# A change to a kernel

A Trainium2 kernel in raw Bass. Each change is traced through the code before it is run; then its result is given, and at the end why.

## The inputs

From the reference program:

~~~python
D_MODEL = 1024
BATCH = 1
SEQ = 512
DEPTH = 1
GRID_W = 64
CTX_LEN = 256
SSD_EXPAND = 2
D_INNER = SSD_EXPAND * D_MODEL
SSD_HEADDIM = 64
SSD_HEADS = D_INNER // SSD_HEADDIM
SSD_GROUPS = 4
SSD_STATE = 128
SSD_CONV = 5
SSD_CHUNK = 128
D_BC = SSD_GROUPS * SSD_STATE
D_XBC = D_INNER + 2 * D_BC
POOL_WINDOWS = (2, 4, 8, 16)
POOL_WIDTH = D_MODEL
POOL_GROUPS = len(POOL_WINDOWS)
POOL_GROUP_DIM = POOL_WIDTH // POOL_GROUPS
IN_SPLITS = (D_INNER, D_INNER + D_XBC, D_INNER + D_XBC + 2 * SSD_HEADS,
             D_INNER + D_XBC + 2 * SSD_HEADS + POOL_WIDTH)
IN_COLS = IN_SPLITS[-1] + 2 * D_MODEL
MOE_GROUPS = 4
MOE_EXPERTS_PER_GROUP = 8
MOE_EXPERTS = MOE_GROUPS * MOE_EXPERTS_PER_GROUP
MOE_TOP_K = 2
D_EXPERT = 512
MOE_BLOCK = 256
DEEPNORM_ALPHA = (2.0 * DEPTH) ** 0.25
DEEPNORM_BETA = (8.0 * DEPTH) ** -0.25
NORM_EPS = 1e-5
HEAD_DIM = 64
ATTN_HEADS = 8
ATTN_WIDTH = ATTN_HEADS * HEAD_DIM
ROPE_DIM = HEAD_DIM // 4
ROPE_THETA = 500000.0
HG_HEADS = 4
def setup_inputs(seed=0):
    out = dict(first_inputs(seed))
    for name, value in second_inputs(seed + 1).items():
        if name != "x":
            out[name + "_2"] = value
    return out
def setup_inputs(seed=0):
    import zlib
    import numpy as np
    out = dict(_drawn_inputs(seed))
    spreads = {}
    factors = {'ctx': 3.192,
     'conv_b': 4.468,
     'd_skip': 3.529,
     'b_router_group': 4.961,
     'b_router_expert': 6.749,
     'ffn1_norm_2': 5.463,
     'mix_norm_2': 3.493,
     'q_norm_2': 8.0,
     'k_norm_2': 8.0,
     'hg_out_norm_2': 7.486,
     'ffn2_norm_2': 7.761}
    for name, (base, spread) in spreads.items():
        noise = np.random.default_rng([zlib.crc32(name.encode()), seed]).standard_normal(out[name].shape)
        drawn = base * np.exp(spread * noise) if base else spread * noise
        out[name] = __import__('jax').numpy.asarray(drawn.astype(out[name].dtype))
    for name, factor in factors.items():
        out[name] = (out[name] * factor).astype(out[name].dtype)
    return out
~~~

## The kernel

This version passes the check below. Parts that the changes do not touch are left out, as marked.

~~~python
from contextlib import ExitStack
import numpy as np
import concourse.bass as bass
from concourse import mybir
F32 = mybir.dt.float32
FR = mybir.dt.float32r
I32 = mybir.dt.int32
U32 = mybir.dt.uint32
ALU = mybir.AluOpType
ACT = mybir.ActivationFunctionType
AX = mybir.AxisListType
ALPHA = 2.0 ** 0.25
# ... lines 13 to 61 left out
    def next(self, key=None):
        self.n += self.step
        if key is not None:
            self.at[key] = self.n
        return self.sem, self.step
    def mark(self, key):
        self.at[key] = self.n
    def when(self, key):
        return self.sem, self.counted.get(key, 1)
# ... lines 71 to 75 left out
    def wait_ge(self, sem, value):
        if value > self.passed.get(sem.name, 0):
            self.e.wait_ge(sem, value)
            self.passed[sem.name] = value
class Banks:
# ... lines 81 to 84 left out
    def take(self, pe, key):
        i, signal, done = self.free.pop(0)
        if signal is not None:
            pe.wait_ge(*signal.when(done))
        self.of[key] = i
        return self.banks[i]
    def give(self, key, signal, done):
        self.free.append((self.of[key], signal, done))
# ... lines 93 to 117 left out
        self.slot, self.before, self.half, self.half_before = [], [], [], []
        self.taken, self.done, self.lends, self.backs = {}, {}, [], []
# ... lines 120 to 168 left out
        self.pe_out, self.dve_out, self.act_out = pe_out, dve_out, act_out
# ... lines 170 to 172 left out
        self.n, self.key, self.hi, self.lo = n, key, hi, lo
class Weights:
    def __init__(self, nc, I, source, slots, halves, events, loads, w_hi, w_lo, pe_out):
        self.nc, self.I, self.source, self.slots, self.halves = nc, I, source, slots, halves
        self.loads, self.w_hi, self.w_lo, self.pe_out = loads, w_hi, w_lo, pe_out
# ... lines 178 to 182 left out
    def take(self, pe, *key, kind="split"):
        n = self.n
        self.n += 1
        self.events.append(("take", key, kind))
        slot, half = (self.plan.slot[n], self.plan.half[n]) if self.plan.keys else (0, 0)
        shape = resolve(self.I, key).shape
        w = shape[1] * shape[2]
        if kind == "raw":
            pe.wait_ge(*self.loads[slot].when(n))
            return Tile(n, key, self.raw(slot, shape), None)
        pe.wait_ge(*(self.w_hi if kind == "whole" else self.w_lo).when(n))
        return Tile(n, key, *(self.halves[:, half, j, 0:w].rearrange("p (a b) -> p a b", a=shape[1]) for j in range(2)))
    def done(self, tile):
        self.events.append(("done", tile.key, None))
        self.pe_out.mark(("used", tile.n))
# ... lines 198 to 238 left out
    def hi(self, act, *key, taken=False, itself=False):
        while self.hi_made < (self.upto(key) if itself else self.end(key, taken)):
            n = self.hi_made
            self.hi_made += 1
            if self.plan.keys[n][1] == "raw":
                continue
            hi, _lo, raw = self.views(n)
            act.wait_ge(*self.loads[self.plan.slot[n]].when(n))
            if self.plan.half_before[n] is not None:
                act.wait_ge(*self.pe_out.when(("used", self.plan.half_before[n])))
            self.nc.scalar.activation(hi, raw, ACT.Copy).then_inc(*self.w_hi.next(n))
    def lo(self, dve, *key, taken=False, itself=False):
        while self.lo_made < (self.upto(key) if itself else self.end(key, taken)):
            n = self.lo_made
            self.lo_made += 1
            if self.plan.keys[n][1] != "split":
                continue
            hi, lo, raw = self.views(n)
            dve.wait_ge(*self.w_hi.when(n))
            self.nc.vector.tensor_tensor(lo, raw, hi.bitcast(F32), ALU.subtract).then_inc(*self.w_lo.next(n))
def build(nc, I, outT, counted):
# ... lines 260 to 263 left out
    with ctx:
        def sem(name):
            return ctx.enter_context(nc.semaphore(name))
        def signal(name, step=1):
            made[name] = Signal(sem(name), counted.get(name, {}), step)
            return made[name]
        psum = Banks([ctx.enter_context(nc.psum_tensor(f"bank{i}", [128, 512], F32)) for i in range(8)],
                     counted.get("banks", {}))
        pe, dve, act, pool, sp = (Engine(e) for e in (nc.tensor, nc.vector, nc.scalar, nc.gpsimd, nc.sync))
        pe_out, dve_out, act_out, pool_out = (signal(n) for n in ("pe_out", "dve_out", "act_out", "pool_out"))
        w_hi, w_lo = signal("w_hi"), signal("w_lo")
        w_load = [signal(f"w_load{i}", 16) for i in range(NRAW)]
        w_early = [signal(f"w_early{i}", 16) for i in range(NMORE)]
        w_more = [signal(f"w_more{i}", 16) for i in range(NMORE)]
        params_in, consts_in, x_again, ctx_in = (signal(n, 16) for n in ("params_in", "consts_in", "x_again", "ctx_in"))
        sel_in = signal("sel_in", 16)
        x_in = [signal(f"x_in{i}", 16) for i in range(2)]
        spilled = [signal(f"spilled{i}", 16) for i in range(2)]
        z_in = [signal(f"z_in{i}", 16) for i in range(2)]
        yz_out = [signal(f"yz_out{i}", 16) for i in range(2)]
# ... lines 284 to 289 stand in the diff
        base = nc.sbuf_base - 4 * WORDS
        at = [0]
        def place(name, shape, dt=F32, off=None):
# ... lines 293 to 295 left out
            o_ = at[0] if off is None else off
            w = (w + 7) // 8 * 8
            if off is None:
# ... lines 299 to 301 left out
        cur = [0]
        def here(name, shape, dt=F32):
            w = 1
            for x in shape[1:]:
                w *= x
            t_ = place(name, shape, dt, off=cur[0])
            cur[0] += (w + 7) // 8 * 8
            return t_
        def phase(start):
            cur[0] = start
# ... lines 312 to 314 left out
        YZD = nc.dram_tensor("yz_scratch", (16, 128, 512), F32, kind="Internal").ap()
# ... lines 316 to 332 left out
        RA = place("RA", [128, 512])
        TMP = [place(f"tmp{i}", [128, 512]) for i in range(6)]
# ... lines 335 to 376 left out
        assert cur[0] <= W0 + 4096 + 8192
# ... lines 378 to 382 left out
        ZB = [SQ2, RA]
        phase(W1)
        ACC = here("ACC", [128, 8, 512])
        AT = cur[0]
        YL_ = here("YL_", [128, 8, 512], FR)
        YH = here("YH", [128, 8, 512], FR)
        phase(W0)
        UU = [[here(f"U{i}{p}", [128, 4, 256], FR) for p in "hl"] for i in range(2)]
        phase(AT)
# ... lines 392 to 400 stand in the diff
        rt = here("rt", [128, 4900])
        LGT = here("LGT", [36, 512])
        assert cur[0] <= AT + 8192
        phase(W1)
        XG = [here(f"XG{i}", [128, 1024]) for i in range(2)]
        XGh = [here(f"XGh{i}", [128, 8, 128], FR) for i in range(2)]
        XGl = [here(f"XGl{i}", [128, 8, 128], FR) for i in range(2)]
        YO = [here(f"YO{i}", [128, 1024]) for i in range(2)]
        GT = [here(f"GT{i}", [128, 512]) for i in range(2)]
        GTh = [here(f"GTh{i}", [128, 4, 128], FR) for i in range(2)]
        GTl = [here(f"GTl{i}", [128, 4, 128], FR) for i in range(2)]
        more = here("more", [128, NMORE, 1024])
        phase(W1)
        YI = here("YI", [128, 4, 2, 1024])
        phase(W1)
        FAh = here("FAh", [128, 11, 512], FR)
        FAl = here("FAl", [128, 11, 512], FR)
        phase(W1)
# ... lines 419 to 496 left out
        ring = Weights(nc, I, lambda k: resolve(I, k),
                       [raw[:, i, :] for i in range(NRAW)] + [early[:, i, :] for i in range(NMORE)]
                       + [more[:, i, :] for i in range(NMORE)], HLB, counted.get("tiles", []),
                       w_load + w_early + w_more, w_hi, w_lo, pe_out)
        def prod(bank, parts, start=True, stop=True, ready=None):
            n = len(parts)
            for i, (ah, al, bh, bl) in enumerate(parts):
                if ready:
                    pe.wait_ge(*ready[i])
                mm(bank, ah, bh, start=(start and i == 0), stop=False)
                mm(bank, ah, bl, start=False, stop=False)
                ins = mm(bank, al, bh, start=False, stop=(stop and i == n - 1))
            return ins
        def feature(bank, w, xh, xl, k0=0, n=8, **kw):
            return prod(bank, [(w.hi[:, k, :], w.lo[:, k, :], xh[:, k0 + k, :], xl[:, k0 + k, :]) for k in range(n)],
                        **kw)
# ... lines 513 to 542 left out
        def pe_first(q, half):
            ks = range(4 * half, 4 * half + 4)
# ... lines 545 to 587 left out
        def pe_fill():
            for name in ("wz", "wg"):
                for q in range(FIRST if name == "wz" else 0, 16):
                    w = ring.take(pe, name, q)
                    bank = psum.take(pe, (name, q))
                    for half in range(2):
                        ks = range(4 * half, 4 * half + 4)
# ... lines 595 to 613 left out
        def pe_turn(key, srcs, signal, ready=None):
            bank = psum.take(pe, key)
            if ready:
                pe.wait_ge(*ready)
# ... lines 618 to 643 left out
        def pe_scan(gap):
            w = ring.take(pe, "wdt", 0)
            bank, bank2 = psum.take(pe, "dt"), psum.take(pe, "dtc")
            prod(bank[0:64, :], [(w.hi[:, k, :], w.lo[:, k, :], HTh[:, k, :], HTl[:, k, :]) for k in range(8)],
                 ready=[dve_out.when(("ht", k)) for k in range(8)]).then_inc(*pe_out.next("dt"))
            psum.give("dt", act_out, "dt")
            prod(bank2[0:64, 0:256], [(w.hi[:, k, :], w.lo[:, k, :], HCh[:, k, :], HCl[:, k, :]) for k in range(8)],
                 ready=[dve_out.when(("hc", k)) for k in range(8)]).then_inc(*pe_out.next("dtc"))
# ... lines 652 to 694 left out
            for g in range(4):
                made = []
                for kind, xc in ORDER[g]:
# ... lines 698 to 700 left out
                    feature(bank[:, :], w, HTh, HTl).then_inc(*pe_out.next(("conv", xc)))
                    psum.give(("conv", xc), act_out, ("in", xc))
                    if kind != "c":
                        bank = psum.take(pe, ("convc", xc))
                        pe.wait_ge(*dve_out.when(("hc", 7)))
                        feature(bank[:, 0:256], w, HCh, HCl).then_inc(*pe_out.next(("convc", xc)))
# ... lines 707 to 727 left out
                for d in range(2):
                    bank = psum.take(pe, ("state", g, d))
                    pe.wait_ge(*dve_out.when(("xcw", g, d)))
                    pe.wait_ge(*dve_out.when(("turnc", 16 + g)))
# ... lines 732 to 735 left out
                for step in range(4):
# ... lines 737 to 756 left out
                    for d in range(2):
                        psum.give(("off", g, step, d), dve_out, ("tq", g, step, d))
# ... lines 759 to 775 left out
            return gating
        def pe_rms(name):
            bank = psum.take(pe, ("square", name))
# ... lines 779 to 792 stand in the diff
                    psum.give(("wa", n, c), dve_out if n else act_out, ("wa", n, c))
                if n == 0:
                    for _g in gating:
                        pass
                    bank = psum.take(pe, "yzsum")
# ... lines 798 to 803 stand in the diff
                    U = UU[g % 2]
                    ws = [ring.take(pe, "pm", g, a, kind="whole") for a in range(2)]
                    for j in range(2):
                        bank = psum.take(pe, ("pm", g, j))
# ... lines 808 to 812 left out
                                ins = mm(bank[:, a:b], U[p][:, i, cols(j)], ws[i // 2].hi[:, i % 2, a:b], start=first_,
                                         stop=(i == 3 and p == 1))
                        ins.then_inc(*pe_out.next(("pm", g, j)))
# ... lines 816 to 821 stand in the diff
                    if g % 2 == 0:
                        pw = ring.take(pe, "pw", 2 * g)
                    for m in range(2):
                        bank = psum.take(pe, ("pw", g, m))
                        kk = 2 * (g % 2)
                        pe.wait_ge(*dve_out.when(("pm", g, 1)))
                        prod(bank[:, :], [(pw.hi[:, kk + k, cols(m)], pw.lo[:, kk + k, cols(m)], D[0][:, k, :],
                                           D[1][:, k, :]) for k in range(2)]).then_inc(*pe_out.next(("pw", g, m)))
# ... lines 830 to 847 stand in the diff
                    raw_wr = ring.take(pe, "wr", 1, kind="raw")
                    bank = psum.take(pe, "gw")
                    pe.wait_ge(*dve_out.when("hgb"))
# ... lines 851 to 855 left out
                elif c == 1:
                    bank = psum.take(pe, ("shift", 1))
                    pe.wait_ge(*dve_out.when(("wo", 0)))
                    mm(bank[:, :], K("o128"), XT[:, 0, :], start=True, stop=True).then_inc(*pe_out.next(("shift", 1)))
                elif c == 6:
# ... lines 861 to 993 left out
        def pe_ffn(name, w1, w3, w2):
            for half in range(2):
                for f in range(11):
                    for w_ in (w1, w3):
                        w = ring.take(pe, w_, 11 * half + f)
                        bank = psum.take(pe, (w_, half, f))
                        feature(bank[:, :], w, HTh, HTl, ready=[dve_out.when((name, k)) for k in range(8)]).then_inc(
# ... lines 1001 to 1006 left out
                for c in range(8):
# ... lines 1008 to 1013 left out
                    feature(bank[:, :], w, FAh, FAl, k0=8, n=3, start=False,
                            ready=[dve_out.when(("fa", name, half, f)) for f in range(8, 11)]).then_inc(
# ... lines 1016 to 1020 left out
        def pe_qk():
            for n in range(10):
                if n < 8:
                    w = ring.take(pe, "w2in", n)
                    bank = psum.take(pe, ("qk", n))
                    feature(bank[:, :], w, HTh, HTl, ready=[dve_out.when(("nm", k)) for k in range(8)]).then_inc(
# ... lines 1027 to 1122 left out
        def pe_mix():
# ... lines 1124 to 1169 left out
            for c in range(8):
                w = ring.take(pe, "wo2", c)
                bank = psum.take(pe, ("wo2", c))
                feature(bank[:, :], w, MXh, MXl, ready=[dve_out.when(("mx", k)) for k in range(8)]).then_inc(
# ... lines 1174 to 1176 left out
        def act_modulation(blocks):
            for b in blocks:
# ... lines 1179 to 1181 left out
                activation(TMP[0][:, 0:256], psum[("mrow", b)][:, 0:256], ACT.Copy).then_inc(*act_out.next(("mrow", b)))
        def act_modulation_later():
            for b in range(4, 12):
                for a in range(4):
                    if a == 3:
                        act.wait_ge(*pe_out.when(("mrow", b, 3)))
                        activation(MROW[:, 0:256], psum[("mrow", b)][:, 0:256], ACT.Copy).then_inc(
# ... lines 1189 to 1191 left out
        def spill(i, key, dst, w):
            act.wait_ge(*pe_out.when(key))
            act.wait_ge(*spilled[i].now())
            activation(FB[i][:, 0:w], psum[key][:, 0:w], ACT.Copy).then_inc(*act_out.next(key))
# ... lines 1196 to 1214 left out
        def act_gate(g):
            def load(j):
                q = 4 * g + j
                act.wait_ge(*spilled[q % 2].when(("wz", q)))
                if q > 1:
                    act.wait_ge(*dve_out.when(("yz", q - 2)))
                nc.scalar.dma_start(ZB[j % 2][:, :], ZD[q]).then_inc(*z_in[j % 2].next(q))
            def store(j):
                q = 4 * g + j
                act.wait_ge(*pool_out.when(("sq", q)))
                activation(YZT[j % 2][:, :], YZT[j % 2][:, :], ACT.Copy, scale=C("ssd_g", q)).then_inc(
                    *act_out.next(("yzs", q)))
                act.wait_ge(*act_out.now())
                nc.scalar.dma_start(YZD[q], YZT[j % 2][:, :]).then_inc(*yz_out[j % 2].next(q))
# ... lines 1229 to 1244 left out
        def act_start():
# ... lines 1246 to 1254 left out
            def rows(ks):
                for k in ks:
                    act.wait_ge(*dve_out.when(("xm", k)))
                    activation(HTh[:, k, :], XT[:, k, :], ACT.Copy).then_inc(*act_out.next(("ht", k)))
# ... lines 1259 to 1269 left out
            for k in range(8):
                act.wait_ge(*dve_out.when(("cm", k)))
                activation(HCh[:, k, :], CTX[:, k, :], ACT.Copy).then_inc(*act_out.next(("hc", k)))
# ... lines 1273 to 1276 left out
        def act_scan(gap):
            ring.hi(act, "wdt", 0)
            act.wait_ge(*pe_out.when("dt"))
            activation(CA[0][0:64, 0:512], psum["dt"][0:64, :], ACT.Copy).then_inc(*act_out.next("dt"))
            act.wait_ge(*pe_out.when("dtc"))
            activation(CA[0][0:64, 512:768], psum["dtc"][0:64, 0:256], ACT.Copy).then_inc(*act_out.next("dtc"))
# ... lines 1283 to 1304 left out
            activation(ats[:, :], psum["ats"][:, :], ACT.Copy).then_inc(*act_out.next("ats"))
            for i in range(2):
                p = slice(64 * i, 64 * i + 64)
                activation(oneh[p, :, 0], km[p, KM["ident"] + 64 * i:KM["ident"] + 64 * i + 64], ACT.Copy).then_inc(
                    *act_out.next("oneh"))
            def place_chunk(g, kind, xc):
# ... lines 1311 to 1319 left out
                activation(dst, psum[("turn", xc)][:, :].rearrange("p (t n) -> p t n", t=4), ACT.Copy).then_inc(
# ... lines 1321 to 1323 left out
            for g in range(4):
                made = []
                for kind, xc in ORDER[g]:
# ... lines 1327 to 1332 left out
                    activation(CB[i][:, 2:514], psum[("conv", xc)][:, :], ACT.Copy).then_inc(*act_out.next(("in", xc)))
                    n = 512
                    if kind != "c":
                        n = 770
                        act.wait_ge(*pe_out.when(("convc", xc)))
                        activation(CB[i][:, 516:772], psum[("convc", xc)][:, 0:256], ACT.Copy).then_inc(
# ... lines 1339 to 1350 left out
                activation(CBT[:, :], psum[("cb", g)][:, :], ACT.Copy).then_inc(*act_out.next(("cb", g)))
# ... lines 1352 to 1356 left out
                for d in range(2):
                    act.wait_ge(*pe_out.when(("state", g, d)))
                    activation(ST[d][:, :], psum[("state", g, d)][:, :], ACT.Copy).then_inc(
                        *act_out.next(("state", g, d)))
                for step in range(4):
                    if step == 3:
# ... lines 1363 to 1379 stand in the diff
            act.wait_ge(*pool_out.when(("scanned", 3)))
            for s in spilled:
                act.wait_ge(*s.now())
            def u_hi(g):
                for m in range(2):
                    i = FETCH[("u", g, m)]
                    act.wait_ge(*fetched[i].when(("u", g, m)))
                    if g > 1:
                        act.wait_ge(*pe_out.when(("pm", g - 2, 1)))
# ... lines 1389 to 1402 stand in the diff
                        act.wait_ge(*pe_out.when(("wa", 0, c)))
# ... lines 1404 to 1429 stand in the diff
                if s_:
                    g = s_ - 1
                    if g % 2 == 0:
                        ring.hi(act, "pw", 2 * g, taken=True)
                    for m in range(2):
                        k = 2 * g + m
                        act.wait_ge(*dve_out.when(("pw", g, m)))
                        activation(YPh[:, k, :], TMP[4 + m][:, :], ACT.Copy).then_inc(*act_out.next(("yp", k)))
                    if g % 2:
                        ring.hi(act, "pw", 2 * g - 2)
            for c in range(8):
                for half, name in enumerate(("ga", "gp")):
                    i = FETCH[(name, c)]
                    act.wait_ge(*fetched[i].when((name, c)))
# ... lines 1444 to 1453 stand in the diff
                for k in ((), (0, 1))[c] if c < 2 else (c,):
                    act.wait_ge(*dve_out.when(("centred", 1, k)))
                    activation(HTh[:, k, :], XT[:, k, :], ACT.Copy, scale=hg_[:, k:k + 1]).then_inc(
# ... lines 1457 to 1460 left out
            act_logs()
            act.wait_ge(*pe_out.when(("mean", 1)))
            activation(TMP[1][:, :], psum[("mean", 1)][:, :], ACT.Copy).then_inc(*act_out.next(("mu", 1)))
# ... lines 1464 to 1466 left out
            activation(LGT[:, :], TMP[1][0:36, :], ACT.Copy, scale=gw[0:36, 0:1]).then_inc(*act_out.next("lgm"))
            act.wait_ge(*dve_out.when(("var", 1)))
            act_rsqrt((1,), RA[:, :], TMP[5][:, :], "eps5")
        def act_router():
# ... lines 1471 to 1477 left out
            for i in range(4):
                for q in range(2):
                    act.wait_ge(*pe_out.when(("hr", i, q)))
                    activation(HR[:, i, cols(4 * q, 4)].rearrange("p (t n) -> p t n", t=4),
                               psum[("hr", i, q)][:, :].rearrange("p (t n) -> p t n", t=4), ACT.Copy).then_inc(
# ... lines 1483 to 1493 left out
        def act_experts(ring, psum, S, blocks):
            def turn_in(j):
                i = j % 2
                for q in range(2):
# ... lines 1498 to 1500 left out
                    activation(XGh[i][:, 4 * q:4 * q + 4, :],
                               psum[("xg", j, q)][:, :].rearrange("p (k n) -> p k n", k=4), ACT.Copy).then_inc(
                        *S.act_out.next(("xg", j, q)))
            def last(j):
# ... lines 1505 to 1510 left out
                for n in range(2):
                    activation(YO[i][:, cols(4 * n, 4)], psum[("yo", j, n)][:, :], ACT.Copy).then_inc(
                        *S.act_out.next(("yo", j, n)))
            turn_in(0)
            for j, (b, e) in enumerate(blocks):
# ... lines 1516 to 1530 left out
                activation(GTh[i][:, :, :], psum[("gt", j)][:, :].rearrange("p (k n) -> p k n", k=4),
                           ACT.Copy).then_inc(*S.act_out.next(("gt", j)))
            last(len(blocks) - 1)
        def act_combine():
# ... lines 1535 to 1538 left out
            def weigh(h, i):
                act.wait_ge(*y_in[4 * h + i].when("y"))
                for k in range(2):
                    y = YI[:, i, k, cols(4 * h, 4)]
                    activation(y, y, ACT.Copy, scale=wk[:, i, k:k + 1]).then_inc(*act_out.next(("yw", h, i)))
# ... lines 1544 to 1561 left out
            activation(TMP[4][:, :], psum[("mean", 2)][:, :], ACT.Copy).then_inc(*act_out.next(("mu", 2)))
# ... lines 1563 to 1579 left out
        def act_scaled(name, k, done):
            act.wait_ge(*dve_out.when(done))
            activation(HTh[:, k, :], XT[:, k, :], ACT.Copy, scale=C(name, k)).then_inc(*act_out.next((name, k)))
# ... lines 1583 to 1589 left out
        def act_ffn(name, w1, w3, w2, after):
            for half in range(2):
                for f in range(11):
# ... lines 1593 to 1601 left out
                    activation(FAh[:, f, :], TMP[f % 2][:, :], ACT.Copy).then_inc(*act_out.next(("fa", name, half, f)))
# ... lines 1603 to 1607 left out
        def act_qk():
            for n in range(10):
                if n < 8:
# ... lines 1611 to 1613 left out
                    if n == 1:
                        act.wait_ge(*pe_out.when("rtok"))
                        activation(rtok, psum["rtok"][:, 0:8], ACT.Copy).then_inc(*act_out.next("rtok"))
# ... lines 1617 to 1716 left out
        def rest(out, whole, hi, key):
            tensor_tensor(out, whole, hi.bitcast(F32), ALU.subtract).then_inc(*dve_out.next(key))
# ... lines 1719 to 1814 left out
        def dve_scan(gap):
# ... lines 1816 to 1867 left out
            def place_chunk(g, kind, xc):
# ... lines 1869 to 1872 left out
                dve.wait_ge(*pe_out.when(("turnc", xc)))
                dst = XC[:, :, cols(xc - 4 * g)] if kind == "x" else Bc[:, :, :]
                nc.vector.tensor_copy(dst, psum[("turnc", xc)][:, 0:256].rearrange("p (t n) -> p t n", t=2)).then_inc(
# ... lines 1876 to 1885 left out
            for g in range(4):
                made = []
                for kind, xc in ORDER[g]:
# ... lines 1889 to 1894 left out
                    elif m > 2:
                        had, before = chunks[m - 3]
                        if had != "c":
                            dve.wait_ge(*pe_out.when(("turnc", before)))
# ... lines 1899 to 1948 left out
                for step in range(4):
                    cs_ = (step, 3 - step)
                    if step < 3:
# ... lines 1952 to 1956 left out
                        for d in range(2):
                            dve.wait_ge(*pe_out.when(("off", g, step, d)))
# ... lines 1959 to 1968 left out
                    for d in range(2):
                        dve.wait_ge(*pe_out.when(("off", g, step, d)))
                        if step:
                            dve.wait_ge(*pool_out.when(("y", g, step - 1, d)))
                        tensor_tensor(r8(TQ[d][:, :]), r8(psum[("off", g, step, d)][:, :]),
# ... lines 1974 to 1977 left out
                for h in range(8):
                    e = E4[h % 2][0][:, :]
                    dve.wait_ge(*act_out.when(("dec", g, h)))
                    tensor_tensor(e, e, CBT[:, :], ALU.mult).then_inc(*dve_out.next(("e", g, h)))
                    if h < 7:
# ... lines 1983 to 1994 stand in the diff
            for s in spilled:
                dve.wait_ge(*s.when("all"))
            def u_lo(g):
                for m in range(2):
                    i = FETCH[("u", g, m)]
                    dve.wait_ge(*act_out.when(("u", g, m)))
# ... lines 2001 to 2015 stand in the diff
                    tensor_tensor(ACC[:, c, :], psum[("wa", 1, c)][:, :], ACC[:, c, :], ALU.add).then_inc(
                        *dve_out.next(("wa", 1, c)))
# ... lines 2018 to 2020 left out
                    pass
            dve.wait_ge(*pe_out.when(("wa", 1, 7)))
# ... lines 2023 to 2032 stand in the diff
                if s_:
                    g = s_ - 1
                    if g % 2 == 0:
                        ring.lo(dve, "pw", 2 * g, taken=True)
                    for m in range(2):
                        k = 2 * g + m
                        dve.wait_ge(*pe_out.when(("pw", g, m)))
                        dve.wait_ge(*counts_in.when("rc"))
                        if k > 1:
                            dve.wait_ge(*dve_out.when(("yp", k - 2)))
                        scalar_tensor_tensor(out=TMP[4 + m][:, :], in0=psum[("pw", g, m)][:, :],
                                             scalar=C("pool_scale", k), in1=RC[:, g, :], op0=ALU.mult,
                                             op1=ALU.mult).then_inc(*dve_out.next(("pw", g, m)))
                    for m in range(2):
                        k = 2 * g + m
                        dve.wait_ge(*act_out.when(("yp", k)))
                        rest(YPl[:, k, :], TMP[4 + m][:, :], YPh[:, k, :], ("yp", k))
                    if g % 2:
                        ring.lo(dve, "pw", 2 * g - 2)
            for c in range(8):
                ring.lo(dve, "wb", c)
                i = FETCH[("gp", c)]
                dve.wait_ge(*pe_out.when(("wb", c)))
                dve.wait_ge(*act_out.when(("gp", c)))
                tensor_tensor(TMP[i][:, :], TMP[i][:, :], psum[("wb", c)][:, :], ALU.mult).then_inc(
                    *dve_out.next(("wb", c)))
# ... lines 2059 to 2068 stand in the diff
            dve.wait_ge(*dve_out.when("mod"))
            tensor_tensor(hg_, C("ln1_g", 0, 8), mod[:, 32:40, 0], ALU.mult).then_inc(*dve_out.next())
            tensor_tensor(hb_, C("ln1_b", 0, 8), mod[:, 32:40, 0], ALU.mult).then_inc(*dve_out.next())
# ... lines 2072 to 2075 left out
            for c in range(8):
                if c < 7:
                    ring.lo(dve, "wo", c)
                dve.wait_ge(*pe_out.when(("wo", c)))
                dve.wait_ge(*dve_out.now())
                scalar_tensor_tensor(out=XT[:, c, :], in0=psum[("wo", c)][:, :], scalar=mod[:, 16 + c, 0:1],
                                     in1=XT[:, c, :], op0=ALU.mult, op1=ALU.add).then_inc(*dve_out.next(("wo", c)))
# ... lines 2083 to 2108 left out
            moved(1)
            dve.wait_ge(*act_out.when(("rs", 1)))
            dve.wait_ge(*dve_out.when("lgm"))
# ... lines 2112 to 2117 stand in the diff
            tensor_tensor(XT[:, k, :], XT[:, k, :], TMP[1][:, :], ALU.subtract).then_inc(*dve_out.next(("moved", 1, k)))
        def dve_router():
            def own():
# ... lines 2121 to 2176 left out
            for k in range(9):
                if k < 8 and k > 3:
                    moved(k)
                if k:
                    dve.wait_ge(*dve_out.when(("moved", 1, k - 1)))
                    tensor_tensor(XT[:, k - 1, :], XT[:, k - 1, :], RA[:, :], ALU.mult).then_inc(
# ... lines 2183 to 2527 left out
        def pool_gate(g):
            for j in range(4):
                q = 4 * g + j
                yield
                pool.wait_ge(*dve_out.when(("yz", q)))
# ... lines 2533 to 2537 left out
        def pool_scan():
            pool.wait_ge(*dve_out.when("sq0"))
            gating = iter(())
            for g in range(4):
# ... lines 2542 to 2553 left out
                for step in range(4):
                    for d in range(2):
                        c = (step, 3 - step)[d]
                        pool.wait_ge(*dve_out.when(("y0", g)))
                        pool.wait_ge(*dve_out.when(("tq", g, step, d)))
# ... lines 2559 to 2570 stand in the diff
                i = n % 4
                if n > 3:
                    last = fetches[n - 4]
                    if last[0] == "yz":
                        pool.wait_ge(*dve_out.when(("yh", last[1] // 8, last[1] % 8)))
                    elif last[0] == "u":
                        pool.wait_ge(*dve_out.when(last))
                    elif last[0] == "ga":
                        pool.wait_ge(*pool_out.when(("gam", last[1])))
                    else:
                        pool.wait_ge(*dve_out.when(("mgd", last[1])))
# ... lines 2582 to 2584 left out
                nc.gpsimd.dma_start(v, src).then_inc(*fetched[i].next(key))
# ... lines 2586 to 2589 left out
            pool.wait_ge(*dve_out.when(("scanned", 3)))
            for s in spilled:
                pool.wait_ge(*s.when("all"))
# ... lines 2593 to 2600 stand in the diff
                    if n == 0:
                        next(gating, None)
                        continue
                    pool.wait_ge(*dve_out.when(("wa", 1, c)))
                    pool.wait_ge(*act_out.when(("rs", "yz")))
                    nc.gpsimd.tensor_tensor(ACC[:, c, :], ACC[:, c, :], RA[:, :], ALU.mult).then_inc(
# ... lines 2607 to 2613 left out
            pool.wait_ge(*pe_out.when(("pm", 3, 1)))
            nc.gpsimd.dma_start(XT[:, :, :], I["xT"]).then_inc(*x_again.next("x"))
            for c in range(8):
# ... lines 2617 to 2620 left out
                nc.gpsimd.tensor_tensor(ACC[:, c, :], ACC[:, c, :], TMP[FETCH[("ga", c)]][:, :], ALU.mult).then_inc(
# ... lines 2622 to 2841 left out
def _constants():
# ... lines 2843 to 2889 left out
    pm = np.zeros((4, 512, 512), f)
# ... lines 2891 to 2898 left out
        pm[g] = (within - count[:, None] * np.eye(512, dtype=f)).T
        rc[:, g] = f(1) / count
    pm = pm.reshape(4, 4, 128, 512).transpose(0, 2, 1, 3)
# ... lines 2902 to 2948 left out
~~~

## The check

Each version is built for the chip and then run in the instruction-level simulator with its race detector on. The run must end, and the outputs must be finite and agree with the reference within bounds. A version can fail by a data race, a semaphore race, a deadlock, NaN or inf, wrong values, a read of memory that it has not written, or a refusal by the build. The simulator fills memory that was never written with NaN and refuses most reads of bytes that still belong to an earlier tile. The race detector takes semaphore waits and drains, with what follows from them, as order. Queue order serves between TensorE's matmuls and transposes, except in the row-tile case below; on another engine it does not order a compute instruction's write after an earlier compute instruction's read, whatever the distance. It also counts as data races, when nothing orders them, two engines on one PSUM bank and 32-partition quadrant, reads included; two matmuls from different row tiles of one tiling mode into one bank and quadrant; and two Pool instructions in which different Q7 cores both read or both write the same 16 partitions, the cores being counted from each operand's start partition. A wait on an engine's compute instruction covers its earlier compute instructions. Most reads of SBUF or PSUM bytes last written under another tensor's name are refused, padding included.

## Change 1, to the kernel above

~~~diff
--- before.py
+++ after.py
@@ -284,6 +284,7 @@
         fetched = [signal(f"fetched{i}", 16) for i in range(4)]
         h2_out, tables_in, scattered, result_out = (signal(n, 16) for n in ("h2_out", "tables_in", "scattered", "result_out"))
         counts_in = signal("counts_in", 16)
+        yz_in = [signal(f"yz_in{i}", 16) for i in range(6)]
         gathered = [signal(f"gathered{i}", 16) for i in range(2)]
         y_in = [signal(f"y_in{i}", 16) for i in range(8)]
         arena = ctx.enter_context(nc.sbuf_tensor("arena", [128, WORDS], F32))
@@ -392,9 +393,19 @@
         YPh = here("YPh", [128, 8, 512], FR)
         YPl = here("YPl", [128, 8, 512], FR)
         DD = [[here(f"D{i}{p}", [128, 2, 512], FR) for p in "hl"] for i in range(2)]
+        EARLY_YZ, SPARE = 6, 3
+        phase(AT + 8192)
+        YZB = [here(f"YZB{i}", [128, 512]) for i in range(EARLY_YZ)]
+        phase(AT + 8192)
+        YHs = here("YHs", [128, SPARE, 512], FR)
+        YLs = here("YLs", [128, SPARE, 512], FR)
+        phase(AT + 8192)
+        MGs = here("MGs", [128, 4, 2, 512], FR)
         phase(AT)
-        MGh = here("MGh", [128, 8, 512], FR)
-        MGl = here("MGl", [128, 8, 512], FR)
+        MGt = here("MGt", [128, 4, 2, 512], FR)
+        MG = [(MGs if k < 4 else MGt)[:, k % 4, :, :] for k in range(8)]
+        phase(AT)
+        cur[0] += 8192
         HF = here("HF", [128, 8, 512])
         phase(W1 + 2048)
         HR = here("HR", [128, 4, 1024])
@@ -779,14 +790,16 @@
             pe.wait_ge(*pool_out.when(("sumsq", name, 7)))
             mm(bank[:, :], K("o1024"), SQ[:, :], start=True, stop=True).then_inc(*pe_out.next(("square", name)))
             psum.give(("square", name), act_out, ("ln", name))
+        def yz_rows(n, k):
+            return (YHs[:, k, :], YLs[:, k, :]) if n and k < SPARE else (YH[:, k, :], YL_[:, k, :])
         def pe_branches(gating):
             pe_out.mark("scan")
             for n in range(2):
                 for c in range(8):
                     w = ring.take(pe, "wa", c, 1024 * n)
                     bank = psum.take(pe, ("wa", n, c))
-                    feature(bank[:, :], w, YH, YL_, ready=[dve_out.when(("yh", n, k)) for k in range(8)]).then_inc(
-                        *pe_out.next(("wa", n, c)))
+                    prod(bank[:, :], [(w.hi[:, k, :], w.lo[:, k, :], *yz_rows(n, k)) for k in range(8)],
+                         ready=[dve_out.when(("yh", n, k)) for k in range(8)]).then_inc(*pe_out.next(("wa", n, c)))
                     ring.done(w)
                     if n == 0:
                         next(gating, None)
@@ -798,6 +811,9 @@
                     pe.wait_ge(*pool_out.when(("sq", 15)))
                     mm(bank[:, :], K("o2048"), SQ[:, :], start=True, stop=True).then_inc(*pe_out.next("yzsum"))
                     psum.give("yzsum", act_out, ("ln", "yz"))
+            def wb(bank, w, ks):
+                return prod(bank[:, :], [(w.hi[:, k, :], w.lo[:, k, :], YPh[:, k, :], YPl[:, k, :]) for k in ks],
+                            start=(ks[0] == 0), stop=(ks[-1] == 7), ready=[dve_out.when(("yp", k)) for k in ks])
             for s_ in range(5):
                 if s_ < 4:
                     g = s_
@@ -816,6 +832,10 @@
                         psum.give(("pm", g, j), dve_out, ("pm", g, j))
                     ring.done(ws[0])
                     ring.done(ws[1])
+                if s_ == 4:
+                    wb0 = ring.take(pe, "wb", 0)
+                    bank0 = psum.take(pe, ("wb", 0))
+                    wb(bank0, wb0, range(4))
                 if s_:
                     g = s_ - 1
                     D = DD[g % 2]
@@ -830,18 +850,25 @@
                         psum.give(("pw", g, m), dve_out, ("pw", g, m))
                     if g % 2:
                         ring.done(pw)
-            for c in range(8):
+            wb1 = ring.take(pe, "wb", 1)
+            bank1 = psum.take(pe, ("wb", 1))
+            wb(bank0, wb0, range(4, 6))
+            wb(bank1, wb1, range(6))
+            for c, w, bank in ((0, wb0, bank0), (1, wb1, bank1)):
+                wb(bank, w, range(6, 8)).then_inc(*pe_out.next(("wb", c)))
+                ring.done(w)
+                psum.give(("wb", c), dve_out, ("wb", c))
+            for c in range(2, 8):
                 w = ring.take(pe, "wb", c)
                 bank = psum.take(pe, ("wb", c))
-                feature(bank[:, :], w, YPh, YPl, ready=[dve_out.when(("yp", k)) for k in range(8)]).then_inc(
-                    *pe_out.next(("wb", c)))
+                wb(bank, w, range(8)).then_inc(*pe_out.next(("wb", c)))
                 ring.done(w)
                 psum.give(("wb", c), dve_out, ("wb", c))
             for c in range(8):
                 w = ring.take(pe, "wo", c)
                 bank = psum.take(pe, ("wo", c))
-                feature(bank[:, :], w, MGh, MGl, ready=[dve_out.when(("mg", k)) for k in range(8)]).then_inc(
-                    *pe_out.next(("wo", c)))
+                prod(bank[:, :], [(w.hi[:, k, :], w.lo[:, k, :], MG[k][:, 0, :], MG[k][:, 1, :]) for k in range(8)],
+                     ready=[dve_out.when(("mg", k)) for k in range(8)]).then_inc(*pe_out.next(("wo", c)))
                 ring.done(w)
                 psum.give(("wo", c), dve_out, ("wo", c))
                 if c == 0:
@@ -1363,17 +1390,33 @@
                         act_decayed(g, 0)
                     gap(1, True)
                 for h in range(8):
+                    if g == 3 and h in (3, 5, 7):
+                        act_yz(h // 2 - 1)
                     if h < 7:
                         act_decayed(g, h + 1)
                     gap(1, True)
                 gating = act_gate(g)
             return gating
+        def act_yz(q):
+            n, k = divmod(q, 8)
+            if q < EARLY_YZ:
+                act.wait_ge(*yz_in[q].when(q))
+            else:
+                act.wait_ge(*fetched[FETCH[("yz", q)]].when(("yz", q)))
+            if n and k < SPARE:
+                act.wait_ge(*dve_out.when(("yh", 0, EARLY_YZ - 1)))
+            elif n:
+                act.wait_ge(*pe_out.when(("wa", 0, 7)))
+            activation(yz_rows(n, k)[0], yz_from(q), ACT.Copy).then_inc(*act_out.next(("yh", n, k)))
         def act_logs():
             nc.scalar.preload_act_table_set("natural_log_exp_and_others")
         def act_rsqrt(key, out, bank, eps):
             activation(out, bank, ACT.Ln, bias=K(eps, 1)).then_inc(*act_out.next(("ln", *key)))
             act.wait_ge(*act_out.now())
             activation(out, out, ACT.Exp, scale=-0.5).then_inc(*act_out.next(("rs", *key)))
+        def act_merged(k):
+            act.wait_ge(*dve_out.when(("mgd", k)))
+            activation(MG[k][:, 0, :], ACC[:, k, :], ACT.Copy).then_inc(*act_out.next(("mg", k)))
         def act_branches(gating):
             act.wait_ge(*pe_out.when("scan"))
             act.wait_ge(*dve_out.when(("scanned", 3)))
@@ -1389,14 +1432,13 @@
                     activation(UU[g % 2][0][:, 2 * m:2 * m + 2, :], TMP[i][:, :].rearrange("p (a b) -> p a b", a=2),
                                ACT.Copy).then_inc(*act_out.next(("u", g, m)))
             for n in range(2):
+                for k in range(3, 8):
+                    act_yz(8 * n + k)
                 if n:
+                    act_logs()
                     act.wait_ge(*pe_out.when("yzsum"))
-                for k in range(8):
-                    i = FETCH[("yz", 8 * n + k)]
-                    act.wait_ge(*fetched[i].when(("yz", 8 * n + k)))
-                    if n:
-                        act.wait_ge(*pe_out.when(("wa", 0, 7)))
-                    activation(YH[:, k, :], TMP[i][:, :], ACT.Copy).then_inc(*act_out.next(("yh", n, k)))
+                    act.wait_ge(*dve_out.when(("yz", 15)))
+                    act_rsqrt(("yz",), RA[:, :], psum["yzsum"][:, :], "eps5")
                 for c in range(8):
                     ring.hi(act, "wa", c, 1024 * n)
                     if n == 0:
@@ -1404,26 +1446,24 @@
                         activation(ACC[:, c, :], psum[("wa", 0, c)][:, :], ACT.Copy).then_inc(
                             *act_out.next(("wa", 0, c)))
                         next(gating, None)
+                        if 1 < c < 2 + SPARE:
+                            act_yz(8 + c - 2)
                     elif c in (3, 5):
                         u_hi(c // 5)
                 if n == 0:
                     for _g in gating:
                         pass
-                    act_logs()
-                    act.wait_ge(*pe_out.when("yzsum"))
-                    act.wait_ge(*dve_out.when(("yz", 15)))
-                    act_rsqrt(("yz",), RA[:, :], psum["yzsum"][:, :], "eps5")
             act.wait_ge(*pe_out.when(("wa", 1, 7)))
             for s_ in range(5):
                 if s_ < 4:
                     g = s_
-                    ring.hi(act, "pm", g, 1, taken=True)
                     for j in range(2):
                         act.wait_ge(*pe_out.when(("pm", g, j)))
                         if g > 1:
                             act.wait_ge(*pe_out.when(("pw", g - 2, 1)))
                         activation(DD[g % 2][0][:, j, :], psum[("pm", g, j)][:, :], ACT.Copy).then_inc(
                             *act_out.next(("pm", g, j)))
+                    ring.hi(act, "pm", g, 1, taken=True)
                     ring.hi(act, "pm", g, 1)
                     if g < 2:
                         u_hi(g + 2)
@@ -1444,10 +1484,12 @@
                     activation(TMP[i][:, :], TMP[i][:, :], ACT.Sigmoid, bias=C("b_gate", 8 * half + c)).then_inc(
                         *act_out.next((name, c)))
                 ring.hi(act, "wb", c)
+                if c in range(1, 5):
+                    act.wait_ge(*pe_out.when(("pw", 3, 1)))
+                    act_merged(c - 1)
             act.wait_ge(*pe_out.when(("wb", 7)))
-            act.wait_ge(*dve_out.when(("mgd", 7)))
-            for k in range(8):
-                activation(MGh[:, k, :], ACC[:, k, :], ACT.Copy).then_inc(*act_out.next(("mg", k)))
+            for k in range(4, 8):
+                act_merged(k)
             for c in range(8):
                 if c < 7:
                     ring.hi(act, "wo", c)
@@ -1983,12 +2025,20 @@
                         dve_decayed(g, h + 1)
                     if h:
                         add_y(g, h - 1)
+                    if g == 3 and h in (3, 5, 7):
+                        dve.wait_ge(*pe_out.when(("off", 3, 3, 1)))
+                        dve_yz(h // 2 - 1)
                     gap(1, True)
                 add_y(g, 7)
                 dve_out.mark(("y", g))
                 dve_out.mark(("scanned", g))
                 gating = dve_gate(g)
             return gating
+        def dve_yz(q):
+            n, k = divmod(q, 8)
+            dve.wait_ge(*act_out.when(("yh", n, k)))
+            h, l = yz_rows(n, k)
+            rest(l, yz_from(q), h, ("yh", n, k))
         def dve_branches(gating):
             dve.wait_ge(*pe_out.when("scan"))
             dve.wait_ge(*pool_out.when(("scanned", 3)))
@@ -2001,15 +2051,14 @@
                     rest(UU[g % 2][1][:, 2 * m:2 * m + 2, :], TMP[i][:, :].rearrange("p (a b) -> p a b", a=2),
                          UU[g % 2][0][:, 2 * m:2 * m + 2, :], ("u", g, m))
             for n in range(2):
-                if n:
-                    dve.wait_ge(*pe_out.when("yzsum"))
-                for k in range(8):
-                    dve.wait_ge(*act_out.when(("yh", n, k)))
-                    rest(YL_[:, k, :], TMP[FETCH[("yz", 8 * n + k)]][:, :], YH[:, k, :], ("yh", n, k))
+                for k in range(3, 8):
+                    dve_yz(8 * n + k)
                 for c in range(8):
                     ring.lo(dve, "wa", c, 1024 * n)
                     if n == 0:
                         next(gating, None)
+                        if 1 < c < 2 + SPARE:
+                            dve_yz(8 + c - 2)
                         continue
                     dve.wait_ge(*pe_out.when(("wa", 1, c)))
                     dve.wait_ge(*act_out.when(("wa", 0, c)))
@@ -2023,10 +2072,10 @@
             for s_ in range(5):
                 if s_ < 4:
                     g = s_
-                    ring.lo(dve, "pm", g, 1, taken=True)
                     for j in range(2):
                         dve.wait_ge(*act_out.when(("pm", g, j)))
                         rest(DD[g % 2][1][:, j, :], psum[("pm", g, j)][:, :], DD[g % 2][0][:, j, :], ("pm", g, j))
+                    ring.lo(dve, "pm", g, 1, taken=True)
                     ring.lo(dve, "pm", g, 1)
                     if g < 2:
                         u_lo(g + 2)
@@ -2059,10 +2108,10 @@
                 dve.wait_ge(*dve_out.now())
                 dve.wait_ge(*pool_out.when(("gam", c)))
                 tensor_tensor(ACC[:, c, :], ACC[:, c, :], TMP[i][:, :], ALU.add).then_inc(*dve_out.next(("mgd", c)))
-            dve.wait_ge(*pe_out.when(("wb", 7)))
-            for k in range(8):
-                dve.wait_ge(*act_out.when(("mg", k)))
-                rest(MGl[:, k, :], ACC[:, k, :], MGh[:, k, :], ("mg", k))
+                if c in range(2, 6):
+                    dve_merged(c - 2)
+            for k in range(4, 8):
+                dve_merged(k)
             dve.wait_ge(*x_again.when("x"))
             for c in range(8):
                 tensor_scalar(XT[:, c, :], XT[:, c, :], ALPHA, None, ALU.mult).then_inc(*dve_out.next())
@@ -2112,6 +2161,9 @@
             tensor_tensor(LGT[:, :], LGT[:, :], RA[0:36, :], ALU.mult).then_inc(*dve_out.next("lgs"))
             for k in range(2, 4):
                 moved(k)
+        def dve_merged(k):
+            dve.wait_ge(*act_out.when(("mg", k)))
+            rest(MG[k][:, 1, :], ACC[:, k, :], MG[k][:, 0, :], ("mg", k))
         def moved(k):
             dve.wait_ge(*act_out.when(("mu", 1)))
             dve.wait_ge(*dve_out.when(("h2", k)))
@@ -2559,12 +2611,19 @@
                         pool.wait_ge(*pool_out.now())
                         nc.gpsimd.tensor_tensor(Y[:, c, :], Y[:, c, :], TQ[d][:, :], ALU.add).then_inc(
                             *pool_out.next(("y", g, step, d)))
+                if g == 3:
+                    pool.wait_ge(*pe_out.when(("turnc", 15)))
+                    for q in range(EARLY_YZ):
+                        pool.wait_ge(*yz_out[q % 2].when(q))
+                        nc.gpsimd.dma_start(YZB[q][:, :], YZD[q]).then_inc(*yz_in[q].next(q))
                 pool_out.mark(("scanned", g))
                 gating = pool_gate(g)
             return gating
-        fetches = ([("yz", q) for q in range(16)] + [("u", g, m) for g in range(4) for m in range(2)]
+        fetches = ([("yz", q) for q in range(EARLY_YZ, 16)] + [("u", g, m) for g in range(4) for m in range(2)]
                    + [(name, c) for c in range(8) for name in ("ga", "gp")])
         FETCH = {key: n % 4 for n, key in enumerate(fetches)}
+        def yz_from(q):
+            return (YZB[q] if q < EARLY_YZ else TMP[FETCH[("yz", q)]])[:, :]
         def pool_branches(gating):
             def fetch(key, src):
                 n = fetches.index(key)
@@ -2593,8 +2652,7 @@
             for n in range(2):
                 if n:
                     nc.gpsimd.dma_start(RC[:, :, :], I["rc"]).then_inc(*counts_in.next("rc"))
-                for k in range(8):
-                    q = 8 * n + k
+                for q in range(8 * n if n else EARLY_YZ, 8 * n + 8):
                     pool.wait_ge(*yz_out[q % 2].when(q))
                     fetch(("yz", q), YZD[q])
                 for c in range(8):
~~~

### Trace

1. The diff in order.
 - Semaphores: adds `yz_in[0..5]`, step 16.
 - Memory: adds `YZB[0..5]`, `YHs`/`YLs` (3 rows each) and `MGs` at `AT + 8192`, plus `MGt` at `AT`. `HF` stays at `AT + 8192`.
 - PE: `yz_rows` selects the "wa" operands. `wb0` and `wb1` are opened early in two banks. "wo" reads `MG`.
 - ACT: `act_yz(0..2)` run in scan group 3, and `act_yz(8..10)` inside the n=0 loop at c=2,3,4. The log table load and rsqrt move to n=1. `ring.hi("pm", ..., taken=True)` moves after the D copies. `act_merged` is added.
 - DVE: mirrored, with `dve_yz` and `dve_merged`.
 - Pool: six early loads go into `YZB`. `fetches` now starts at yz 6. The fetch loop covers q=6,7 for n=0 and q=8..15 for n=1.

2. Space and aliases in words. `YH` and `YL_` are 4096 each, so they end at AT+8192. `YPh` and `YPl` cover the same 8192, and DD covers AT+8192..12288. `YZB` is 6*512=3072, `YHs` covers +8192..9728, `YLs` covers +9728..11264, and `MGs` covers +8192..12288. All lie inside the span DD already had, so the end does not grow.

3. Can `YHs`, written by `act_yz(8)`, hit `YZB[0]` while it is still read? ACT waits `("yh", 0, 5)` from DVE, which is the last DVE read of `YZB[5]`. Each DVE read followed the ACT read of the same q. `YLs` is written by DVE only after ACT's `("yh",1,k)`. The alias is ordered.

4. DD against `YHs`: ACT passes `("wa", 1, 7)` before writing DD, and PE has then read every yz row. `MGs` against DD: ACT waits `("pw", 3, 1)` before `act_merged(0)`, and pw itself waited for both D halves. `MGt` (rows 4 to 7) over `YPh`: ACT waits `("wb", 7)` first, and DVE follows through `("mg", k)`. These close.

5. `HF` now shares bytes with `MGs`. Its writers are left out. Anything computed from the layer norm after "wo" depends on all eight "wo" products, which have then read MG. The printed lines show no conflict.

6. Early scan copies. Pool passes `("tq", 3, 3, 1)` before it issues the `YZB` loads, and that DVE instruction waited for `("off", 3, 3, 1)`. ACT's `yz_in[q]` wait therefore carries the PE order too. The stores q=0..5 belong to gate groups 0 and 1, issued before group 3's h loop. Each `yz_in` has one DMA and reaches 16. The scan tenants of those bytes are left out.

7. FETCH renumbering: yz 6..15 take n=0..9, u(0,0) is n=10 with slot 2, ga(0) is n=18 with slot 2, and gp(0) has slot 3. The readers all use `FETCH[...]`, and Pool's `fetch` takes the same `n % 4` from `fetches.index(key)`. Reuse at n>3 waits on `fetches[n-4]`. For example, yz 10 is n=4 and waits for yz 6's `("yh",0,6)`. The indices agree.

8. Who issues yz 8, and when? ACT in n=0, c=2, after its third `next(gating, None)`, executes `act_yz(8)`. Since q=8 is not below `EARLY_YZ`, it waits `fetched[2].when(("yz", 8))`. On Pool that DMA is issued only at n=1. Before it come all eight `next(gating, None)` calls of Pool's n=0 loop.

9. Pool's gate by hand. `pool_gate(3)` is `for j in range(4)`: `yield`, then `pool.wait_ge(*dve_out.when(("yz", q)))` with q=12..15. One yield per tile is printed. Call 1 stops at the first yield, call 2 waits for yz 12, call 3 for 13, call 4 for 14, and call 5 for 15. Even with a second yield hidden in the tail of each tile, call 8 would have passed the wait for 15. Pool thus needs DVE's yz 15 before it fetches yz 8.

10. Can DVE reach yz 15 first? DVE at n=0 also calls `next(gating, None)` once per c. At c=2 it then runs `dve_yz(8)`, which waits `act_out.when(("yh", 1, 0))`, the very copy ACT is holding. DVE has had three gate steps by then (c=0,1,2). A gate of four tiles stepped like Pool's has done tiles 12 and 13 only. The bodies of `dve_gate` and of `act_gate`'s stepping are left out, so this count is an inference.

11. Does ACT's side support that inference? `load(3)` for q=15 waits `("yz", 13)`, and `store(j)` waits Pool's `("sq", q)`. ACT follows its eight steps with `for _g in gating: pass`, a drain that allows for steps left even after eight. Having z 15 loaded and activated after three steps would need the four tiles squeezed into the first three. Group 3's generator is created at the end of the scan loop and returned, so no printed step precedes c=0.

12. The cycle is then: ACT waits for the DMA of yz 8; Pool waits for DVE's yz 15 before issuing it; DVE waits for ACT's `("yh",1,0)`, with the gate tile 15 later in its own stream. PE cannot help, because it only supplies wa(0,c). The old code had no such cycle: ACT and DVE asked for yz 8 only at n=1, after their gates were finished.

13. The wb hunk. At s_=4 PE takes `wb0` before pw(3,*), while ACT and DVE next wait on pw(3). `wb0`'s halves must have been made by the end of s_=3, through a `ring.hi("pm", ...)` or pw call. `end()` and the plan are left out. The reordered `pm` calls have the same dependence. Rows 0..3 of yp come from g=0 and 1, so `wb(range(4))` is otherwise satisfied. The bank split `start`/`stop` is right: k=0 starts, k=7 stops, and each group has its own bank.

14. Moved rsqrt: the RA write waits for `("yz", 15)`, and Pool's multiply waits for `("rs","yz")`. The table load precedes Ln. It is ordered.

15. Forecast. The aliases and slot numbers hold up. The strongest fault is yz 8 being consumed in the middle of n=0 while Pool issues it only after all of group 3's gate work. That stops ACT, DVE and Pool on every schedule, unless the unseen generators finish four tiles in three steps. A deadlock is the likely first failure.

Verdict before the run: it deadlocks (chance of passing: 27 in 100).

### Result

The version deadlocked.

~~~text
DeadlockException: Deadlock detected!
simulate(): machine quiescent with 12 timeline(s) still parked — deadlock:
  Core 0: PL waits for DVE, DVE waits for ACT, ACT waits for PL.
  The program has branches, so an instruction said to be still to come may never run.
  Core 0: PL is stuck at I-7752 (EventSemaphore, just before kernel.py:2586): dve_out (Sem101) is 525 and must be >= 527. DVE I-7405 (TensorTensor, kernel.py:1760) would add 1, but DVE is stuck at it; 896 more instructions would add to it.
  Core 0: DVE is stuck at I-7405 (TensorTensor, kernel.py:1760): act_out (Sem102) is 261 and must be >= 262. ACT I-7096 (Activation, kernel.py:1410) would add 1, but ACT is stuck at it; 638 more instructions would add to it.
  Core 0: ACT is stuck at I-7096 (Activation, kernel.py:1410): fetched2 (Sem135) is 0 and must be >= 16. PL I-7763 (DMACopy, kernel.py:2644
~~~

## Trying a fix

Step 12 found this cycle. In the message, ACT's `fetched2` at 0 is yz 8's unissued load, DVE's 262 is `("yh", 1, 0)`, and Pool's 527 is likely a group 3 gate tile. Pool must issue yz 8 to 10 before its n=0 gate calls.

~~~diff
--- before.py
+++ after.py
@@ -2653,5 +2653,5 @@
                 if n:
                     nc.gpsimd.dma_start(RC[:, :, :], I["rc"]).then_inc(*counts_in.next("rc"))
-                for q in range(8 * n if n else EARLY_YZ, 8 * n + 8):
+                for q in (range(8 + SPARE, 16) if n else range(EARLY_YZ, 8 + SPARE)):
                     pool.wait_ge(*yz_out[q % 2].when(q))
                     fetch(("yz", q), YZD[q])
~~~

Pool now issues yz 6 to 10 before its gate calls. Only yz 10 reuses a slot: it waits for `("yh", 0, 6)`, which DVE reaches before its own gate calls. The stores of 8 to 10 belong to group 2, likely finished in the scan. Fetch order and slots stay. The risks are a left-out ACT gate step that needs a later DVE step, and the early `wb0`, whose halves rest on left-out code. Chance of passing: 70 in 100.

The patched version passed the check.

The run confirms that issuing yz 8 to 10 earlier removes the cycle; it was simulated, not run on a chip. The patch cures the fault and keeps the whole change. "Pool must issue yz 8 to 10 before its n=0 gate calls" is too strong: each load need only precede the Pool wait that depends on its consumer. That group 2's stores end in the scan was a guess. The early `wb0` was not tested alone.

## Why change 1 failed

What decides is that no engine may reach a wait whose increment lies behind its own later instructions. This comes from the printed program order and the message. Before the change, ACT and DVE asked for yz 8 at n=1, after their n=0 gate calls, so Pool's issue at n=1 was in time. The debugging page of the Trainium skill lists unsatisfiable semaphore waits as a cause of hangs, so a chip would hang as well.

The trace in hindsight. The forecast of a deadlock was right, and steps 8 to 12 decided it. One side remark is false: step 12's "it only supplies wa(0,c)". PE at n=0 also steps its own `next(gating, None)` and makes "yzsum", without effect on the cycle. Steps 9, 10 and 11 inferred the gate's pace with all of `dve_gate` and parts of `pool_gate` and `act_gate` left out. The message settles that the gate blocks Pool while DVE waits for ACT; it does not show that 15 is the tile on which Pool is parked. Steps 5, 6 and 13 also left hidden lines open; the patched version keeps those changes and passed the check.

To carry over. When consumers of a fetched row are moved ahead in their engines' program order, check that the issuing engine starts that fetch before any wait of its own, those inside interleaved generators included, that needs an increment which comes after those consumers.
